# A change to a kernel

A Trainium2 kernel in raw Bass. Each change is traced through the code before it is run; then its result is given, and at the end why.

## The inputs

From the reference program:

~~~python
D_MODEL = 2048
BATCH = 1
SEQ = 256
DEPTH = 2
W_CONV = D_MODEL // 2
HEAD_DIM = 64
N_Q_HEADS = (D_MODEL // 2) // HEAD_DIM
N_KV_HEADS = N_Q_HEADS // 4
GQA_GROUP = N_Q_HEADS // N_KV_HEADS
W_ATT = N_Q_HEADS * HEAD_DIM
W_KV = N_KV_HEADS * HEAD_DIM
W_MIX = W_CONV + W_ATT
IN_SPLITS = [W_CONV, W_CONV, W_CONV, W_ATT, W_KV, W_KV, W_ATT]
W_IN = sum(IN_SPLITS)
CONV_WIDTH = 31
CONV_PAD = CONV_WIDTH // 2
WINDOW = 128
BLK = 128
NUM_BUCKETS = 32
MAX_DISTANCE = 128
PLE_DIM = 256
EPS = 1e-6
NEG = -1e30
DEPTH_2 = 1
D_MIX = D_MODEL
RWKV_HEAD = 64
RWKV_WIDTH = D_MIX // 2
RWKV_HEADS = RWKV_WIDTH // RWKV_HEAD
DECAY_LORA = 64
AAA_LORA = 64
GATE_LORA = 160
GN_EPS = 64e-5
QK_NOPE = 128
QK_ROPE = 64
V_HEAD = 128
MLA_WIDTH = D_MIX - RWKV_WIDTH
MLA_HEADS = MLA_WIDTH // V_HEAD
Q_LORA = 512
KV_LORA = 512
ROPE_THETA = 10000.0
Q_BLOCK = 128
D_FF = 5632
CONV_W = 3
NORM_EPS = 1e-6
NEG_INF = -1e30
D_IN = sum(IN_SPLITS_2)
_drawn_inputs = setup_inputs
def setup_inputs(seed=0):
    out = dict(first_inputs(seed))
    for name, value in second_inputs(seed + 1).items():
        if name != "x":
            out[name + "_2"] = value
    return out
def setup_inputs(seed=0):
    import zlib
    import numpy as np
    out = dict(_drawn_inputs(seed))
    spreads = {}
    factors = {'norm_g': 4.811,
     'conv_b': 3.686,
     'cln_g': 6.134,
     'cln_b': 7.198,
     'sink': 8.0,
     'pe_g': 3.612,
     'rwkv_w2_2': 32.399,
     'rwkv_k_k_2': 15.575,
     'rwkv_gn_w_2': 11.149,
     'rwkv_gn_b_2': 31.183,
     'mla_q_norm_g_2': 8.0,
     'mla_kv_norm_g_2': 5.586,
     'ffn_conv_b_2': 19.193,
     'rwkv_k_a_2': 3.38,
     'ffn_norm_g_2': 5.172}
    for name, (base, spread) in spreads.items():
        noise = np.random.default_rng([zlib.crc32(name.encode()), seed]).standard_normal(out[name].shape)
        drawn = base * np.exp(spread * noise) if base else spread * noise
        out[name] = jnp.asarray(drawn.astype(out[name].dtype))
    for name, factor in factors.items():
        out[name] = (out[name] * factor).astype(out[name].dtype)
    return out
~~~

## The kernel

This version passes the check below. Parts that the changes do not touch are left out, as marked.

~~~python
import numpy as np
from contextlib import ExitStack
import concourse.bass as bass
from concourse import mybir
F32 = mybir.dt.float32
F32R = mybir.dt.float32r
I32 = mybir.dt.int32
ALU = mybir.AluOpType
ACT = mybir.ActivationFunctionType
AX = mybir.AxisListType
P = 128
D = 2048
T = 256
KB = D // P
DEPTH = 2
HEADS, KV_HEADS, DH = 16, 4, 64
TAPS, PAD = 31, 15
# ... lines 18 to 38 left out
    UNITS += [("out", _l, n) for n in range(16)] + [("pg", _l, n) for n in range(16)]
UNITS += [("in2", 0, n) for n in range(IN2_UNITS)]
UNITS += [("uq", 0, n) for n in range(3)] + [("ukv", 0, n) for n in range(4)] + [("out2", 0, n) for n in range(16)]
UNITS += [("gu", 0, n) for n in range(2 * FF_CHUNKS[0])] + [("down", 0, n) for n in range(2 * KB)]
UNITS += [("gu", 1, n) for n in range(2 * FF_CHUNKS[1])] + [("down", 1, n) for n in range(KB)]
NU = len(UNITS)
COLS = {}
def _cols():
    at = 0
    for l in range(DEPTH):
        for name, n in (("norm_g", KB), ("conv_w", CB * (TAPS + 1)), ("cln_g", CB), ("cln_b", CB), ("pe_g", KB)):
            COLS[name, l] = (at, n)
            at += n
    for name, n in (("final_g", KB), ("attn_g", KB), ("mu", IN2_UNITS), ("w0", RW_B), ("a0", RW_B), ("k_k", RW_B),
                    ("k_a", RW_B), ("r_k", RW_B), ("gn_w", RW_B), ("gn_b", RW_B), ("q_g", 4), ("kv_g", 4),
                    ("ffn_g", KB), ("ff_w", 3 * FF_KB), ("ff_b", FF_KB), ("final_g2", KB)):
        COLS[name, 0] = (at, n)
        at += n
    return at
NPAR = _cols()
class Sig:
    def __init__(self, ctx, nc, name):
        self.sem = ctx.enter_context(nc.semaphore(name))
        self.base = 0
    def __call__(self, n):
        return self.sem, self.base + n
    def passed(self, n):
        self.base += n
class Chain:
    def __init__(self, sig):
        self.sig, self.n, self.i, self.per, self.eng = sig, 0, 0, 0, None
    def start(self, eng):
        self.eng, self.n = eng, 0
        return self
    def end(self):
        self.sig.passed(self.n)
        self.n = 0
    def __call__(self, ins):
        ins.then_inc(self.sig.sem, 1)
        self.n += 1
        self.eng.wait_ge(self.sig.sem, self.sig.base + self.n + self.i * self.per)
    def loop(self, i, per):
        self.end()
        self.i, self.per = i, per
    def looped(self, times):
        assert self.n == self.per, (self.n, self.per)
        self.sig.passed(self.n * times)
        self.i = self.per = self.n = 0
def program(nc, xT, pT, weights, params, sinks, rel_bias, lora, positions, consts, onehot, band_mask, masks, inv_freq, table, chunk_mats, out):
    ctx = ExitStack()
    with ctx:
        word = 0
        def place(name, shape, dtype=F32, at=None):
            nonlocal word
            n = int(np.prod(shape[1:]))
            n = (n + 7) // 8 * 8
            if at is None:
                at, word = word, word + n
            assert 4 * (at + n) <= room, (name, at + n, room // 4)
            return nc.alloc_sbuf_tensor_at(name, list(shape), dtype, offset=base + 4 * at)
        base = (nc.sbuf_base + 31) // 32 * 32
        room = (nc.sbuf_usable_end - base - 512) // 32 * 32
        ctx.enter_context(nc.sbuf_tensor("slab", [P, room // 4], F32))
        raw = place("raw", [P, RING, UNIT])
        low = place("low", [P, RING, UNIT], F32R, at=0)
        whi = place("whi", [P, RING, UNIT], F32R)
        hT = place("hT", [P, KB, T])
        ident = place("ident", [P, P])
        ones = place("ones", [P, P])
        head_ones = place("head_ones", [P, P])
        par = place("par", [P, NPAR])
        sink_b = place("sink_b", [P, DEPTH * HEADS])
        word_rows = word
        rs = place("rs", [P, T])
        ssq = place("ssq", [P, T])
        sq = place("sq", [P, T])
        t0 = place("t0", [P, T + 8])
        t1 = place("t1", [P, T + 8])
# ... lines 117 to 125 stand in the diff
        opnd = [place("opA", [P, KB, 2 * T], F32R), place("opB", [P, KB, 2 * T], F32R)]
        arena = word
        arena_n = room // 4 - arena
        ps = ctx.enter_context(nc.psum_tensor("ps", [P, 8, 512], F32))
        def par_of(name, l=0):
            at, n = COLS[name, l]
            return par[:, at:at + n]
        def sig(name):
            return Sig(ctx, nc, name)
        loaded = sig("loaded")
        raw_in = [sig(f"raw_in{r}") for r in range(RING)]
        hi_done, lo_done, mm_done, ev_done = sig("hi_done"), sig("lo_done"), sig("mm_done"), sig("ev_done")
        dve_chain, act_chain, pool_chain = Chain(sig("dve_step")), Chain(sig("act_step")), Chain(sig("pool_step"))
        h_new, hi_new, sq_done = sig("h_new"), sig("hi_new"), sig("sq_done")
        stat_in, stat_mm, stat_ms, stat_rt, rs_done = (sig(n) for n in ("stat_in", "stat_mm", "stat_ms", "stat_rt", "rs_done"))
        stored = sig("stored")
        def load_unit(sp, u, x=None):
            r = u % RING
            sp.dma_start(raw[:, r, :], weights[u if x is None else x, :, :]).then_inc(raw_in[r].sem, 16)
        def spread(x, n, at=1):
            dims = [list(d) for d in x.ap]
            return bass.AP(tensor=x.tensor, offset=x.offset, ap=dims[:at] + [[0, n]] + dims[at:])
        def wlo(s, a=0, b=UNIT):
            return low[:, s, a:b]
        def sp_unit(sp, u0, j, i=0):
            sp.wait_ge(mm_done.sem, 4 * i + (u0 + j + 1))
            load_unit(sp, u0 + j + RING, None if isinstance(i, int) and i == 0 else 4 * i + (u0 + j + RING))
        def act_split(act, u0, j, i=0):
            v = u0 + j + LEAD
            act.wait_ge(raw_in[v % RING].sem, 16 * i + 16 * (v // RING + 1))
            act.activation(whi[:, v % RING, :], raw[:, v % RING, :], ACT.Copy).then_inc(hi_done.sem, 1)
        def dve_split(v_, u0, j, i=0, width=UNIT):
            v = u0 + j + LEAD
            v_.wait_ge(hi_done.sem, 4 * i + (v + 1))
            v_.tensor_tensor(wlo(v % RING, 0, width), raw[:, v % RING, 0:width], whi[:, v % RING, 0:width].bitcast(F32),
                             ALU.subtract).then_inc(lo_done.sem, 1)
        def pool_split(pool, u0, j, i=0):
            v = u0 + j + LEAD
            pool.wait_ge(hi_done.sem, 4 * i + (v + 1))
            pool.tensor_tensor(wlo(v % RING), raw[:, v % RING, :], whi[:, v % RING, :].bitcast(F32),
                               ALU.subtract).then_inc(lo_done.sem, 1)
        def products(pe, u, dst, w0, op, k, start, stop):
            s = u % RING
            pe.matmul(dst, whi[:, s, w0:w0 + P], op[:, k, 0:T], start=start, stop=False)
            pe.matmul(dst, whi[:, s, w0:w0 + P], op[:, k, T:2 * T], start=False, stop=False)
            return pe.matmul(dst, wlo(s, w0, w0 + P), op[:, k, 0:T], start=False, stop=stop)
        def pe_unit(pe, u0, j, i, op, kb=KB, k0=0, start=True, stop=True, bank=None, need=1):
            u = u0 + j
            pe.wait_ge(lo_done.sem, 4 * i + (u + 1))
            if need == 1 or start:
                pe.wait_ge(ev_done.sem, 4 * i + (u + 2 - need))
            b = u % 2 if bank is None else bank
            for k in range(kb):
                mm = products(pe, u, ps[:, b, 0:T], k * P, op, k0 + k, start and k == 0, stop and k == kb - 1)
            mm.then_inc(mm_done.sem, 1)
        def units(eng, u0, n, body, chain=None, per=0, first=0):
            turns = n // 4
            if turns > 1:
                with eng.Fori(0, turns) as i:
                    if chain:
                        chain.loop(i, per)
                    for j in range(4):
                        body(j, i, j)
                if chain:
                    chain.looped(turns)
                done = 4 * turns
            else:
                done = 0
            for m in range(done, n):
                body(m, 0, m)
        par_in = sig("par_in")
        x_in = [sig(f"x_in{q}") for q in range(4)]
        table_mm, table_sb, table_out = sig("table_mm"), sig("table_sb"), sig("table_out")
        sq_in = sig("sq_in")
        sqs = [place(f"sqs{x}", [P, KB, T], at=area + x * KB * 2 * T) for x in range(2)]
        rb = place("rb", [BUCKETS, HEADS], at=arena)
        oh = place("oh", [BUCKETS, 512], at=arena + 16)
# ... lines 203 to 212 left out
        with nc.Block() as block:
# ... lines 214 to 247 left out
            def _(v):
                v.memset(small[:, 0:1], 0.0).then_inc(ev_done.sem, 2)
# ... lines 250 to 276 left out
        def stat_dve(v, bank=7):
# ... lines 278 to 280 left out
            v.reciprocal(rs[:, :], sq[:, :]).then_inc(rs_done.sem, 1)
# ... lines 282 to 288 left out
        a_in = place("a_in", [P, CB, T + 2 * PAD], at=arena)
        y_ln = place("y_ln", [P, CB, T], at=arena + CB * (T + 2 * PAD))
        U = place("U", [P, 28, T], at=arena + CB * (T + 2 * PAD) + CB * T)
# ... lines 292 to 307 left out
        def ln_v(v, m, op):
# ... lines 309 to 311 left out
            if m == 2:
                v.wait_ge(*ln_mm(1))
                v.tensor_scalar(t0[:, 0:T], ps[:, 2, 0:T], -1.0 / (CB * P), None, ALU.mult).then_inc(ln_dve.sem, 1)
                v.wait_ge(*ln_dve(3))
                v.tensor_tensor(y_ln[:, :, :], y_ln[:, :, :], spread(t0[:, 0:T], CB), ALU.add).then_inc(ln_dve.sem, 1)
            if m == 4:
                v.wait_ge(*ln_mm(2))
                v.tensor_scalar(t1[:, 0:T], ps[:, 3, 0:T], 1.0 / (CB * P), EPS, ALU.mult, ALU.add).then_inc(ln_dve.sem, 1)
                v.wait_ge(*ln_act(3))
                v.reciprocal(t1[:, 0:T], t2[:, 0:T]).then_inc(ln_dve.sem, 1)
                v.wait_ge(*ln_dve(6))
                v.tensor_tensor(y_ln[:, :, :], y_ln[:, :, :], spread(t1[:, 0:T], CB), ALU.mult).then_inc(ln_dve.sem, 1)
            if m == 6:
                v.wait_ge(*ln_act(3 + CB))
                v.wait_ge(*ln_act(4 + CB))
                v.scalar_tensor_tensor(y_ln[:, :, :], sq8, 1.0, y_ln[:, :, :], ALU.add, ALU.mult).then_inc(ln_dve.sem, 1)
                v.wait_ge(*ln_dve(8))
                v.scalar_tensor_tensor(y_ln[:, :, :], y_ln[:, :, :], 0.25, az, ALU.mult, ALU.mult).then_inc(ln_dve.sem, 1)
                v.wait_ge(*ln_dve(9))
            if m == 7:
                v.wait_ge(*ln_act(5 + CB))
                v.tensor_tensor(op[:, 0:CB, T:2 * T], y_ln[:, :, :], op[:, 0:CB, 0:T].bitcast(F32), ALU.subtract)
        def ln_a(act, m, op, l):
            g, b = par_of("cln_g", l), par_of("cln_b", l)
            if m == 0:
                act.wait_ge(*ln_dve(1))
                act.activation(sq8, az, ACT.Tanh, scale=0.5).then_inc(ln_act.sem, 1)
            if m == 3:
                act.wait_ge(*ln_dve(4))
                act.activation(sq8, y_ln[:, :, :], ACT.Square).then_inc(ln_act.sem, 1)
            if m == 4:
                act.wait_ge(*ln_dve(5))
                act.activation(t2[:, 0:T], t1[:, 0:T], ACT.Sqrt).then_inc(ln_act.sem, 1)
            if m == 5:
                act.wait_ge(*ln_dve(7))
                for c in range(CB):
                    act.activation(y_ln[:, c, :], y_ln[:, c, :], ACT.Identity, scale=g[:, c:c + 1], bias=b[:, c:c + 1]).then_inc(ln_act.sem, 1)
                act.wait_ge(*ln_act(3 + CB))
                act.wait_ge(*ln_mm(2))
                act.activation(sq8, y_ln[:, :, :], ACT.Tanh, scale=0.5).then_inc(ln_act.sem, 1)
            if m == 6:
                act.wait_ge(*table_out(16))
                act.wait_ge(*ln_dve(9))
                act.activation(op[:, 0:CB, 0:T], y_ln[:, :, :], ACT.Copy).then_inc(ln_act.sem, 1)
        def phase_in(l, u0, op, nxt):
            conv_w = par_of("conv_w", l).rearrange("p (c k) -> p c k", k=TAPS + 1)
            with nc.Block() as block:
                @block.sync
                def _(sp):
                    units(sp, u0, 44, lambda j, i, m: sp_unit(sp, u0, j, i))
                    sp.wait_ge(*table_out(16))
                @block.scalar
                def _(act):
                    stat_act(act)
                    def glu(j, i, m):
                        act_split(act, u0, j, i)
                        if j % 2:
                            act.wait_ge(ev_done.sem, 4 * i + (u0 + j + 3))
                            act.activation(t2[:, 0:T], t1[:, 0:T], ACT.Tanh, scale=0.5).then_inc(tanh_out.sem, 1)
                    units(act, u0, 16, glu)
                    units(act, u0 + 16, 20, lambda j, i, m: act_split(act, u0 + 16, j, i))
                    for m in range(8):
                        act_split(act, u0 + 36, m)
                        ln_a(act, m, nxt, l)
                @block.vector
                def _(v):
                    link = dve_chain.start(v)
                    link(v.memset(a_in[:, :, :], 0.0))
                    stat_dve(v)
                    def conv(part, cc):
                        y = ps[:, 4 + cc % 2, 0:T]
                        k0 = sum(taps_in_part[:part])
                        for k in range(k0, k0 + taps_in_part[part]):
                            taps, w = a_in[:, cc, k:k + T], conv_w[:, cc, k:k + 1]
                            if k == 0:
                                link(v.tensor_scalar(y, taps, w, conv_w[:, cc, TAPS:TAPS + 1], ALU.mult, ALU.add))
                            elif k < TAPS - 1:
                                link(v.scalar_tensor_tensor(y, taps, w, y, ALU.mult, ALU.add))
                            else:
                                link(v.scalar_tensor_tensor(y_ln[:, cc, :], taps, w, y, ALU.mult, ALU.add))
                    val = ps[:, 6, 0:T]
                    for m in range(44):
                        u = u0 + m
                        v.wait_ge(mm_done.sem, u + 1)
# ... lines 396 to 404 stand in the diff
                            conv(m % 4, m // 4 - 1)
                        if m < 16 and m % 2:
                            v.wait_ge(*tanh_out(m // 2 + 1))
                            link(v.scalar_tensor_tensor(a_in[:, m // 2, PAD:PAD + T], t2[:, 0:T], 1.0, val, ALU.add, ALU.mult))
                        if m == 35:
                            v.memset(small[:, 4:5], 0.0).then_inc(ln_dve.sem, 1)
                        if m >= 36:
                            ln_v(v, m - 36, nxt)
                    link.end()
                @block.tensor
                def _(pe):
                    if l:
                        stat_pe(pe)
                    units(pe, u0, 36, lambda j, i, m: pe_unit(pe, u0, j, i, op))
                    for m in range(36, 44):
                        pe_unit(pe, u0, m, 0, op)
                        ln_pe(pe, m - 36)
                @block.gpsimd
                def _(pool):
                    units(pool, u0, 44, lambda j, i, m: pool_split(pool, u0, j, i))
            tanh_out.passed(8)
            ln_mm.passed(2)
            ln_dve.passed(9)
            ln_act.passed(5 + CB)
            stat_passed()
        sm = place("sm", [P, 2, 4, T], at=arena)
        v_tok = place("v_tok", [P, 2, KV_HEADS * DH], at=arena + CB * (T + 2 * PAD))
        bias_t = place("bias_t", [P, 3, 2, BAND], at=arena + CB * (T + 2 * PAD) + 2 * KV_HEADS * DH)
        assert 2 * KV_HEADS * DH + 6 * BAND <= 2 * CB * T, "the attention's buffers lie over those of the conv branch"
        att_probsT = [place(f"probsT{x}", [P, 2, 8, P], at=area + x * KB * 2 * T) for x in range(2)]
        att_keysT = [place(f"keysT{x}", [P, KV_HEADS, T], at=area + x * KB * 2 * T + 16 * P) for x in range(2)]
        att_norm = [place(f"att_norm{x}", [P, 2, 2, P], at=area + x * KB * 2 * T + 16 * P + KV_HEADS * T) for x in range(2)]
        att = {n: sig("att_" + n) for n in ("keys", "vT", "vtok", "gate", "gated", "scores", "biased", "exps", "probsT", "probsT_read",
                                             "out", "normed", "outT", "mixed", "hi", "lo", "bias_used")}
        bias_in = [sig(f"bias_in{x}") for x in range(3)]
        p_ins = [place(f"p_in{x}", [P, PE_KB, T], at=area + x * KB * 2 * T + KB * T) for x in range(2)]
        p_hls = [place(f"p_hl{x}", [P, PE_KB, 2 * T], F32R, at=area + x * KB * 2 * T + KB * T + PE_KB * T) for x in range(2)]
        p_loaded, p_hi, e_got, e_half = (sig(n) for n in ("p_loaded", "p_hi", "e_got", "e_half"))
        def phase_attention(l, op):
            q, k, vv, bz = U[:, 8:16, :], U[:, 16:18, :], U[:, 18:20, :], U[:, 20:28, :]
            pairs = HEADS // 2
            sink = sink_b[:, l * HEADS:(l + 1) * HEADS]
            gate_t = a_in[:, :, 0:T]
            probsT, keysT, o_norm = att_probsT[l % 2], att_keysT[l % 2], att_norm[l % 2]
            mixed_t = (t0, t1)
            p_in, p_hl = p_ins[l % 2], p_hls[l % 2]
            with nc.Block() as block:
                @block.sync
                def _(sp):
                    sp.dma_start(p_in[:, :, :], pT[l, :, :, :].rearrange("k p t -> p k t")).then_inc(p_loaded.sem, 16)
                    for hp in range(pairs):
                        if hp >= 3:
                            sp.wait_ge(*att["bias_used"](hp - 2))
                        row = table[2 * hp:2 * hp + 2, :, :]
                        toeplitz = bass.AP(tensor=row.tensor, offset=row.offset + P - 1, ap=[[511, P], [512 * P, 2], [1, BAND]])
                        sp.dma_start(bias_t[:, hp % 3, :, :], toeplitz).then_inc(bias_in[hp % 3].sem, 16)
                @block.scalar
                def _(act):
                    def exps(hp):
                        s = st[:, hp % 3, :]
                        act.wait_ge(*att["biased"](hp + 1))
                        for x in range(4):
                            act.activation(sm[:, hp % 2, x, :], sm[:, hp % 2, x, :], ACT.Exp, bias=s[:, 4 + x:5 + x], accum_out=s[:, 12 + x:13 + x])
                        act.activation(s[:, 16:20], s[:, 8:12], ACT.Exp).then_inc(att["exps"].sem, 1)
                    for j in range(KV_HEADS):
                        for e in range(2):
                            act.activation(keysT[DH * e:DH * e + DH, j, :], k[DH * (j % 2):DH * (j % 2) + DH, j // 2, :], ACT.Copy).then_inc(att["keys"].sem, 1)
                    act.activation(gate_t, bz, ACT.Tanh, scale=0.5).then_inc(att["gate"].sem, 1)
                    act.wait_ge(*p_loaded(16))
                    act.activation(p_hl[:, :, 0:T], p_in[:, :, :], ACT.Copy).then_inc(p_hi.sem, 1)
                    exps(0)
                    for n in range(pairs + 2):
                        if n + 1 < pairs:
                            exps(n + 1)
                        if n < pairs:
                            act.wait_ge(*att["probsT"](n + 1))
                            if n >= 2:
# ... lines 482 to 488 left out
                def _(v):
# ... lines 490 to 495 left out
                    def biased(hp):
# ... lines 497 to 501 left out
                        for e in range(2):
                            for qb in range(2):
                                x = 2 * e + qb
                                ins = v.scalar_tensor_tensor(sm[:, hp % 2, x, :], ps[:, b + e, qb * T:qb * T + T], DH ** -0.5,
# ... lines 506 to 514 left out
                    def normed(hp):
# ... lines 516 to 524 left out
                        v.tensor_tensor(dst, o, spread(s[:, 24:28].rearrange("p (e q) -> p e q", e=2), DH, 3), ALU.mult).then_inc(att["normed"].sem, 1)
# ... lines 526 to 548 left out
                def _(pe):
                    def scores(hp):
                        if hp >= 3:
                            pe.wait_ge(*att["probsT_read"](hp - 2))
                        for e in range(2):
                            r = slice(DH * e, DH * e + DH)
# ... lines 555 to 565 left out
                    for n in range(pairs + 2):
# ... lines 567 to 575 left out
                        if 1 <= n <= pairs:
# ... lines 577 to 582 left out
                            for x in range(4):
                                for kb in range(2):
                                    mm = pe.matmul(ps[:, 6 + hp % 2, x * DH:x * DH + DH], probsT[:, hp % 2, 2 * x + kb, :],
                                                   v_tok[:, kb, DH * (hp // 2):DH * (hp // 2) + DH], start=kb == 0, stop=kb == 1)
# ... lines 587 to 613 left out
        def phase_pe(l, u0):
            sq_, p_hl = sqs[l % 2], p_hls[l % 2]
            with nc.Block() as block:
# ... lines 617 to 627 left out
                def _(v):
# ... lines 629 to 633 left out
                    v.memset(small[:, 1:2], 0.0).then_inc(ev_done.sem, 2)
# ... lines 635 to 661 left out
        def phase_residual(u0, op, nxt, gain=None, gated=False, per_block=1, kb=KB, e_gain=None):
# ... lines 663 to 668 left out
            with nc.Block() as block:
# ... lines 670 to 673 left out
                def _(act):
                    if e_gain is not None:
                        stat_act(act)
                    def body(j, i, m):
                        if not isinstance(i, int) or u0 + m + LEAD < NU:
                            act_split(act, u0, j, i)
                        if gated:
# ... lines 681 to 683 left out
                            act.activation(t1[:, 0:T], ps[:, (u0 + j) % 2, 0:T], ACT.Tanh, scale=0.5).then_inc(ev_done.sem, 1)
# ... lines 685 to 689 left out
                def _(v):
# ... lines 691 to 693 left out
                    def body(j, i, m):
# ... lines 695 to 697 left out
                        if (j + 1) % per_block == 0:
                            c = i * (4 // per_block) + j // per_block if not isinstance(i, int) else m // per_block
                            if e_gain is not None:
                                v.scalar_tensor_tensor(e_raw[:, c, :], e_raw[:, c, :], e_gain[:, c, :], rs[:, :], ALU.mult, ALU.mult)
                            if gated:
                                v.wait_ge(ev_done.sem, 4 * i + (u + 3))
                                link(v.scalar_tensor_tensor(t2[:, 0:T], t1[:, 0:T], 1.0, e_raw[:, c, :], ALU.add, ALU.mult))
                                residual_step(v, link, c, t2[:, 0:T], nxt, gain)
                            else:
                                v.wait_ge(mm_done.sem, 4 * i + (u + 1))
                                residual_step(v, link, c, ps[:, (u // per_block) % 2, 0:T], nxt, gain)
                                v.memset(small[:, 1:2], 0.0).then_inc(ev_done.sem, per_block)
# ... lines 710 to 730 left out
        def phase_between(nxt):
            g, ag = par_of("final_g"), par_of("attn_g")
            with nc.Block() as block:
# ... lines 734 to 746 left out
                def _(v):
                    stat_dve(v)
                    for c in range(KB + 2):
                        if c < KB:
                            v.scalar_tensor_tensor(hT[:, c, :], hT[:, c, :], g[:, c:c + 1], rs[:, :], ALU.mult, ALU.mult).then_inc(h_new.sem, 1)
# ... lines 752 to 760 left out
        def phase_in2(u0, op):
            mu = par_of("mu").rearrange("p (c o) -> p c o", o=1)
            with nc.Block() as block:
# ... lines 764 to 771 left out
                def _(v):
                    link = dve_chain.start(v)
                    link(v.memset(t0[:, 0:1], 0.0))
                    stat_dve(v)
                    def body(j, i, m):
# ... lines 777 to 779 left out
                        v.tensor_tensor(t0[:, 1:T + 1], ps[:, u % 2, 0:T], rs[:, :], ALU.mult).then_inc(ev_done.sem, 1)
                        v.wait_ge(ev_done.sem, 4 * i + (u + 3))
                        link(v.tensor_tensor(t1[:, 0:T], t0[:, 0:T], t0[:, 1:T + 1], ALU.subtract))
                        c = 4 * i + j if not isinstance(i, int) else m
                        link(v.scalar_tensor_tensor(uS[:, c, :], t1[:, 0:T], mu[:, c, :], t0[:, 1:T + 1], ALU.mult, ALU.add))
# ... lines 785 to 832 left out
        at = [half_a]
# ... lines 834 to 855 left out
        def phase_up(u0):
            with nc.Block() as block:
# ... lines 858 to 897 left out
                def _(v):
# ... lines 899 to 929 left out
                    v.memset(small[:, 1:2], 0.0).then_inc(ev_done.sem, 7)
# ... lines 931 to 1111 left out
                @block.tensor
                def _(pe):
                    pe.wait_ge(*rw_a(1))
                    head_sums(pe, tmp4)
                    pe.wait_ge(*rw_v(2))
                    pe.wait_ge(*rw_g(1))
                    head_sums(pe, tmp7)
                @block.scalar
                def _(act):
                    act.wait_ge(*rw_v(1))
                    act.activation(tmp4, kk, ACT.Square).then_inc(rw_a.sem, 1)
                    for n in range(RW_B):
                        ins = act.activation(tmp7[:, n, :], a_gate[:, n, :], ACT.Identity, scale=par_of("k_a")[:, n:n + 1], bias=half_b[:, n:n + 1])
                    ins.then_inc(rw_a.sem, 1)
                    act.wait_ge(*rw_v(2))
                    act.activation(tmp5, tmp5, ACT.Ln).then_inc(rw_a.sem, 1)
                    act.wait_ge(*rw_a(3))
                    act.activation(tmp5, tmp5, ACT.Exp, scale=-0.5).then_inc(rw_a.sem, 1)
                    act.wait_ge(*rw_v(3))
                    act.activation(tmp4, cs, ACT.Exp).then_inc(rw_a.sem, 1)
                    act.activation(lw, lw, ACT.Exp).then_inc(rw_a.sem, 1)
                    act.wait_ge(*rw_a(5))
                    act.activation(cs, cs, ACT.Exp, scale=-1.0).then_inc(rw_a.sem, 1)
                @block.gpsimd
                def _(pool):
                    pool.wait_ge(*rw_v(4))
                    pool.tensor_tensor(tmp7, r_, k_, ALU.mult).then_inc(rw_gs.sem, 1)
                    pool.wait_ge(*rw_gs(1))
                    pool.tensor_tensor(tmp7, tmp7, per_channel("r_k"), ALU.mult).then_inc(rw_g.sem, 1)
                    pool.wait_ge(*rw_v(5))
                    pool.wait_ge(*rw_r(1))
                    for sc in range(2):
                        chunk_end(pool, 1, k_, sc)
                @block.vector
                def _(v):
                    link = dve_chain.start(v)
                    link(v.memset(reset[:, :], 1.0))
                    v.tensor_scalar(half_b[:, 0:RW_B], par_of("k_a"), -1.0, 1.0, ALU.mult, ALU.add)
                    v.tensor_tensor(kk, k_, per_channel("k_k"), ALU.mult).then_inc(rw_v.sem, 1)
                    link(v.memset(reset[:, 0:T:CH], 0.0))
                    for n in range(RW_B):
                        ins = v.tensor_tensor_scan(cs[:, n, :], reset[:, :], lw[:, n, :], 0.0, ALU.mult, ALU.add)
                    link(ins)
                    v.wait_ge(*rw_p(1))
                    v.tensor_scalar(tmp5, sums, 1e-24, None, ALU.max).then_inc(rw_v.sem, 1)
                    v.tensor_tensor(lw, cs, lw, ALU.subtract).then_inc(rw_v.sem, 1)
                    v.wait_ge(*rw_a(2))
                    v.tensor_tensor(k_, k_, tmp7, ALU.mult).then_inc(rw_v.sem, 1)
                    v.wait_ge(*rw_a(4))
                    link(v.tensor_tensor(kk, kk, tmp5, ALU.mult))
                    link(v.tensor_tensor(a_gate, kk, a_gate, ALU.mult))
                    v.wait_ge(*rw_a(5))
                    link(v.tensor_copy(pc[:, :, :], chunked(tmp4)[:, :, :, CH - 1]))
                    v.wait_ge(*rw_gs(1))
                    v.wait_ge(*rw_a(7))
                    v.tensor_tensor(k_, k_, cs, ALU.mult).then_inc(rw_v.sem, 1)
                    link(v.tensor_tensor(a_gate, a_gate, cs, ALU.mult))
                    v.tensor_tensor(r_, r_, tmp4, ALU.mult).then_inc(rw_r.sem, 1)
                    v.wait_ge(*rw_r(1))
                    for sc in range(2):
                        chunk_end(v, 0, a_gate, sc)
                    link(v.scalar_tensor_tensor(kk, kk, -1.0, lw, ALU.mult, ALU.mult))
                    v.wait_ge(*rw_p(2))
                    link(v.tensor_tensor(lw, sums, v_, ALU.mult))
                    link.end()
            rw_a.passed(7)
            rw_v.passed(5)
            rw_p.passed(2)
            rw_g.passed(1)
            rw_gs.passed(1)
            rw_r.passed(1)
        rw_g, rw_gs, rw_r = sig("rwkv_bonus"), sig("rwkv_rk"), sig("rwkv_r")
        def chunk_end(eng, x, src, sc):
            dst = chunk_ends[:, :, sc, x, :].rearrange("p b (c t) -> p b c t", t=CH)
            eng.tensor_tensor(dst, chunked(src)[:, :, 4 * sc:4 * sc + 4, :], spread(pc[:, :, :], CH, 3)[:, :, 4 * sc:4 * sc + 4, :], ALU.mult)
        chunk_ends = place("chunk_ends", [P, RW_B, 2, 2, P], at=area + 4 * RW_B * T)
        lower = place("lower", [P, 32, P], at=area + 6 * RW_B * T)
        inst = place("inst", [P, CH, CH], at=rest0 + 336)
        sol = place("sol", [P, CH, CH], at=rest0 + 336 + 1024)
        prod = place("prod", [P, CH * CH], at=word_rows)
        msk = place("msk", [P, 4, P], at=word_small)
        eye2 = place("eye2", [P, DH], at=word_small + 512)
        lab_in, lab_p, lab_v, swap = sig("lab_in"), sig("lab_p"), sig("lab_v"), sig("swap")
        def phase_solve():
            with nc.Block() as block:
                @block.sync
                def _(sp):
                    sp.dma_start(msk[:, :, :], masks[:, 0:4, :]).then_inc(lab_in.sem, 16)
                    sp.dma_start(eye2[:, :], masks[:, 5, 0:DH]).then_inc(lab_in.sem, 16)
                    sp.wait_ge(*lab_v(8))
                    for c in range(4):
                        sp.dma_start(chunk_mats[32 * c:32 * c + 32, :, :].rearrange("i s t -> s i t"),
                                     lower[32 * c:32 * c + 32, :, 32 * c:32 * c + 32]).then_inc(swap.sem, 16)
                    sp.wait_ge(*swap(64))
                    sp.dma_start(inst[:, :, :], chunk_mats).then_inc(swap.sem, 16)
                    sp.wait_ge(*lab_v(9))
                    sp.dma_start(chunk_mats, sol[:, :, :]).then_inc(swap.sem, 16)
                    sp.wait_ge(*swap(96))
                    for c in range(4):
                        sp.dma_start(lower[32 * c:32 * c + 32, :, 32 * c:32 * c + 32],
                                     chunk_mats[32 * c:32 * c + 32, :, :].rearrange("i s t -> s i t")).then_inc(swap.sem, 16)
                    sp.wait_ge(*swap(160))
                @block.tensor
                def _(pe):
                    for n in range(16):
                        pair, sc = n // 2, n % 2
                        b = 2 + 2 * (n // 2 % 2)
                        if n % 2 == 0 and n >= 4:
                            pe.wait_ge(*lab_v(n // 2 - 1))
                        for h in range(2):
                            r = slice(DH * h, DH * h + DH)
                            t = slice(sc * P, sc * P + P)
                            mm = pe.matmul(ps[:, b + h, sc * P:sc * P + P], a_gate[r, pair, t], kk[r, pair, t], start=True, stop=True)
                        if n % 2:
                            mm.then_inc(lab_p.sem, 1)
                    pe.wait_ge(*lab_v(9))
                    for n in range(WARM):
                        pe.matmul(ps[:, 7, 0:P], ones[:, :], ident[:, :], start=True, stop=True)
                @block.vector
                def _(v):
                    link = dve_chain.start(v)
                    v.memset(sol[:, :, :], 0.0)
                    v.wait_ge(*lab_in(32))
                    for pair in range(RW_B):
                        v.wait_ge(*lab_p(pair + 1))
                        b = 2 + 2 * (pair % 2)
                        for h in range(2):
                            dst = lower[:, 4 * pair + h:4 * pair + h + 3:2, :]
                            ins = v.tensor_tensor(dst, ps[:, b + h, 0:T].rearrange("p (s t) -> p s t", s=2), spread(msk[:, 0, :], 2), ALU.mult)
                        ins.then_inc(lab_v.sem, 1)
                    v.wait_ge(*lab_v(8))
                    link(v.memset(sol[:, :, :].rearrange("p s t -> p (s t)")[:, 0:CH * CH:CH + 1], 1.0))
                    v.wait_ge(*swap(80))
                    for t in range(1, CH):
                        p3 = prod[:, 0:t * t].rearrange("p (j s) -> p j s", s=t)
                        link(v.tensor_tensor(p3, sol[:, 0:t, 0:t], spread(inst[:, 0:t, t], t), ALU.mult))
                        ins = v.tensor_reduce(sol[:, 0:t, t], p3, axis=AX.X, op=ALU.add)
                        if t == CH - 1:
                            ins.then_inc(lab_v.sem, 1)
                        else:
                            link(ins)
                    link.end()
            for s, n in ((lab_in, 32), (lab_p, 8), (lab_v, 9), (swap, 160)):
                s.passed(n)
        stage0 = rest0 + 80
        tokA = place("tokA", [P, 2, 2, P], at=stage0)
        tokV = place("tokV", [P, 2, P], at=stage0 + 512)
        aq = place("aq", [P, 2, 2, P], at=stage0 + 768)
        scm = place("scm", [P, 2, 2, 3, P], at=stage0 + 1280)
        wi = {n: sig("within_" + n) for n in ("tok", "tok_read", "sc", "masked", "G", "G_read", "aq", "aq_read", "ry", "ry_read", "mn", "mn_read")}
        def phase_within():
            items = [(pair, sc) for pair in range(RW_B) for sc in range(2)]
            with nc.Block() as block:
                @block.tensor
                def _(pe):
                    def transposed(n):
                        pair, sc = items[n]
                        t = slice(sc * P, sc * P + P)
                        if n:
                            pe.wait_ge(*wi["tok_read"](n))
                        for x, src in enumerate((kk[:, pair, t], v_[:, pair, t], chunk_ends[:, pair, sc, 0, :], chunk_ends[:, pair, sc, 1, :])):
                            mm = pe.transpose(ps[:, 2, x * P:x * P + P], src, ident[:, :])
                        mm.then_inc(wi["tok"].sem, 1)
                    def scores(n):
# ... lines 1276 to 1279 left out
                        for h in range(2):
                            r = slice(DH * h, DH * h + DH)
# ... lines 1282 to 1287 left out
                    for n, (pair, sc) in enumerate(items):
# ... lines 1289 to 1293 left out
                        for h in range(2):
                            mm = pe.matmul(ps[:, 5, DH * h:DH * h + DH], scm[:, y, h, 1, :], tokV[:, y, DH * h:DH * h + DH], start=True, stop=True)
# ... lines 1296 to 1305 left out
                        for h in range(2):
                            o = slice(DH * h, DH * h + DH)
                            pe.matmul(ps[o, 5, 0:P], aq[:, y, h, 0:DH], scm[:, y, h, 0, :], start=True, stop=True)
                            pe.matmul(ps[o, 5, 3 * P:4 * P], aq[:, y, h, DH:P], scm[:, y, h, 0, :], start=True, stop=False)
                            mm = pe.matmul(ps[o, 5, 3 * P:4 * P], tokV[:, y, DH * h:DH * h + DH], scm[:, y, h, 2, :], start=False, stop=True)
                        mm.then_inc(wi["ry"].sem, 1)
                        for half in range(2):
                            if n:
                                pe.wait_ge(*wi["mn_read"](2 * n - 1 + half))
                            for c in (2 * half, 2 * half + 1):
                                s = slice(CH * c, CH * c + CH)
                                for h in range(2):
                                    o, q = slice(DH * h, DH * h + DH), slice(DH * h, DH * h + DH)
                                    bend, kend = (chunk_ends[s, pair, sc, x, q] for x in range(2))
                                    b = 6 * half + c % 2
                                    pe.matmul(ps[o, b, 0:DH], aq[s, y, h, 0:DH], bend, start=True, stop=True)
                                    pe.matmul(ps[o, b, DH:P], bend, aq[s, y, h, DH:P], start=True, stop=False)
                                    mm = pe.matmul(ps[o, b, DH:P], kend, tokV[s, y, q], start=False, stop=True)
                            mm.then_inc(wi["mn"].sem, 1)
                @block.scalar
                def _(act):
                    def tokens_read(n):
# ... lines 1328 to 1332 left out
                        act.activation(tokA[:, y, :, 0:DH], ps[:, 2, 0:P].rearrange("p (h d) -> p h d", h=2), ACT.Copy)
# ... lines 1334 to 1336 left out
                    for n, (pair, sc) in enumerate(items):
                        y = n % 2
                        act.wait_ge(*wi["G"](n + 1))
                        act.activation(tokA[:, y, :, DH:P], ps[:, 5, 0:P].rearrange("p (h d) -> p h d", h=2), ACT.Copy).then_inc(wi["G_read"].sem, 1)
# ... lines 1341 to 1345 left out
                def _(v):
                    def masked(n):
# ... lines 1348 to 1350 left out
                        v.tensor_tensor(scm[:, n % 2, :, :, :], ps[:, 3:5, 0:3 * P].rearrange("p h (x t) -> p h x t", x=3), spread(msk[:, 1:4, :], 2),
                                        ALU.mult).then_inc(wi["masked"].sem, 1)
                    masked(0)
                    for n, (pair, sc) in enumerate(items):
# ... lines 1355 to 1360 left out
                        for half in range(2):
                            v.wait_ge(*wi["mn"](2 * n + half + 1))
                            for c in (2 * half, 2 * half + 1):
                                v.scalar_tensor_tensor(step_m[:, pair, sc, c, :], eye2[:, :], pc[:, pair, 4 * sc + c:4 * sc + c + 1], ps[:, 6 * half + c % 2, 0:DH],
                                                       ALU.mult, ALU.add)
                                ins = v.tensor_copy(held[:, c, :], ps[:, 6 * half + c % 2, DH:P])
# ... lines 1367 to 1373 left out
        held = place("held", [P, 4, DH], at=word_rows)
        step_m = place("step_m", [P, RW_B, 2, 4, DH], at=area + 6 * RW_B * T)
        step_n = place("step_n", [P, RW_B, 2, 4, DH], at=area + 4 * RW_B * T)
        state = place("state", [P, 2, RW_B, DH], at=stage0)
        ch = {n: sig("chain_" + n) for n in ("state", "next", "y", "y_read")}
        def phase_chain():
            with nc.Block() as block:
                @block.tensor
                def _(pe):
                    for c in range(1, NCH):
# ... lines 1384 to 1386 left out
                        for todo in ("next", "y"):
                            if todo == "next" and c == NCH - 1:
                                continue
                            for pair in range(RW_B):
                                for h in range(2):
                                    r = slice(DH * h, DH * h + DH)
                                    s = state[r, c % 2, pair, :]
                                    if todo == "next":
                                        mm = pe.matmul(ps[r, 2 + h, pair * DH:pair * DH + DH], step_m[r, pair, c // 4, c % 4, :], s, start=True, stop=True)
# ... lines 1396 to 1399 left out
                def _(v):
                    v.tensor_copy(state[:, 1, :, :], step_n[:, :, 0, 0, :]).then_inc(ch["state"].sem, 1)
                    for c in range(1, NCH):
                        if c < NCH - 1:
                            v.wait_ge(*ch["next"](c))
                            for h in range(2):
                                r = slice(DH * h, DH * h + DH)
# ... lines 1407 to 1410 left out
                        for h in range(2):
                            r = slice(DH * h, DH * h + DH)
# ... lines 1413 to 1417 left out
        def phase_norm(op):
            y, rstd, sq_ = kk, tmp5, tmp4
            with nc.Block() as block:
# ... lines 1421 to 1445 left out
                def _(v):
                    link = dve_chain.start(v)
                    v.wait_ge(*rw_p(1))
                    v.scalar_tensor_tensor(y, sums, -1.0 / DH, y, ALU.mult, ALU.add).then_inc(rw_v.sem, 1)
                    v.wait_ge(*rw_p(2))
                    v.tensor_scalar(rstd, sums, 1.0 / DH, GN_EPS, ALU.mult, ALU.add).then_inc(rw_v.sem, 1)
# ... lines 1452 to 1464 left out
        def phase_ffn_up(u0, blocks, c0, op, stats):
# ... lines 1466 to 1468 left out
            with nc.Block() as block:
# ... lines 1470 to 1483 left out
                def _(v):
                    link = dve_chain.start(v)
                    link(v.memset(t0[:, 0:2], 0.0))
                    if stats:
                        stat_dve(v)
                    def body(j, i, m):
# ... lines 1490 to 1493 left out
                        if j % 2 == 0:
                            v.tensor_tensor(t0[:, 2:T + 2], ps[:, u % 2, 0:T], rs[:, :], ALU.mult).then_inc(ev_done.sem, 1)
                            v.wait_ge(ev_done.sem, 4 * i + (u + 3))
                            link(v.tensor_scalar(t1[:, 0:T], t0[:, 2:T + 2], ff_w[:, c + c0, 2:3], ff_b[:, c + c0, :], ALU.mult, ALU.add))
                            link(v.scalar_tensor_tensor(t1[:, 0:T], t0[:, 1:T + 1], ff_w[:, c + c0, 1:2], t1[:, 0:T], ALU.mult, ALU.add))
                            v.scalar_tensor_tensor(t1[:, 0:T], t0[:, 0:T], ff_w[:, c + c0, 0:1], t1[:, 0:T], ALU.mult, ALU.add).then_inc(ff_t.sem, 1)
                        else:
                            v.scalar_tensor_tensor(t3[:, 0:T], ps[:, u % 2, 0:T], 0.5, rs[:, :], ALU.mult, ALU.mult).then_inc(ev_done.sem, 1)
# ... lines 1502 to 1517 left out
        def phase_out():
            g = par_of("final_g2")
            with nc.Block() as block:
# ... lines 1521 to 1527 left out
                def _(v):
                    stat_dve(v)
                    for c in range(KB):
                        v.scalar_tensor_tensor(hT[:, c, :], hT[:, c, :], g[:, c:c + 1], rs[:, :], ALU.mult, ALU.mult).then_inc(h_new.sem, 1)
# ... lines 1532 to 1593 left out
def _lay_out(x):
    units = np.zeros((NU, P, UNIT), np.float32)
    at = 0
# ... lines 1597 to 1600 left out
    for l in range(DEPTH):
        t = _tiles(x["w_in"][l], KB)
        val, glu, az, q, k, v, bz = np.split(t, [8, 16, 24, 32, 34, 36])
        put(np.stack([val, glu], 1).reshape(16, P, UNIT))
# ... lines 1605 to 1635 left out
    for l in range(DEPTH):
# ... lines 1637 to 1639 left out
        col("conv_w", l, w.reshape(TAPS + 1, CB, P).transpose(2, 1, 0))
# ... lines 1641 to 1655 left out
    consts[2, :DH, :DH] = consts[2, DH:, DH:] = 1.0
# ... lines 1657 to 1671 left out
def _masks():
# ... lines 1673 to 1680 left out
    m[:DH, 5, :DH] = m[DH:, 5, :DH] = np.eye(DH)
# ... lines 1682 to 1695 left out
~~~

## The check

Each version is built for the chip and then run in the instruction-level simulator with its race detector on. The run must end, and the outputs must be finite and agree with the reference within bounds. A version can fail by a data race, a semaphore race, a deadlock, NaN or inf, wrong values, a read of memory that it has not written, or a refusal by the build. The simulator fills memory that was never written with NaN and refuses most reads of bytes that still belong to an earlier tile. The race detector takes semaphore waits and drains, with what follows from them, as order. Queue order serves between TensorE's matmuls and transposes, except in the row-tile case below; on another engine it does not order a compute instruction's write after an earlier compute instruction's read, whatever the distance. It also counts as data races, when nothing orders them, two engines on one PSUM bank and 32-partition quadrant, reads included; two matmuls from different row tiles of one tiling mode into one bank and quadrant; and two Pool instructions in which different Q7 cores both read or both write the same 16 partitions, the cores being counted from each operand's start partition. A wait on an engine's compute instruction covers its earlier compute instructions. Most reads of SBUF or PSUM bytes last written under another tensor's name are refused, padding included.

## Change 1, to the kernel above

~~~diff
--- before.py
+++ after.py
@@ -117,9 +117,6 @@
         t2 = place("t2", [P, T + 8])
         t3 = place("t3", [P, T + 8])
         word_small = word
-        a_cur = place("a_cur", [P, T + 2 * PAD])
-        y_cur = place("y_cur", [P, T])
-        w_cur = place("w_cur", [P, TAPS + 1])
         small = place("small", [P, 8])
         st = place("st", [P, 3, 32])
         area = word
@@ -396,9 +393,7 @@
                         if m >= 16:
                             v.tensor_tensor(U[:, m - 16, :], ps[:, u % 2, 0:T], rs[:, :], ALU.mult).then_inc(ev_done.sem, 1)
                         elif m % 2 == 0:
-                            v.tensor_tensor(t0[:, 0:T], ps[:, u % 2, 0:T], rs[:, :], ALU.mult).then_inc(ev_done.sem, 1)
-                            v.wait_ge(ev_done.sem, u + 3)
-                            link(v.tensor_scalar(val, t0[:, 0:T], 0.5, None, ALU.mult))
+                            v.scalar_tensor_tensor(val, ps[:, u % 2, 0:T], 0.5, rs[:, :], ALU.mult, ALU.mult).then_inc(ev_done.sem, 1)
                         else:
                             v.tensor_tensor(t1[:, 0:T], ps[:, u % 2, 0:T], rs[:, :], ALU.mult).then_inc(ev_done.sem, 1)
                         if 4 <= m < 36:
~~~

### Trace

1. Hunk by hunk.
   - Hunk 1 deletes the placements `a_cur`, `y_cur` and `w_cur`, which stood directly after `word_small = word`. It moves `small`, `st`, `area`, `opnd`, `arena` and everything placed relative to them.
   - Hunk 2, in `phase_in` for even m < 16, replaces a DVE write of `t0`, a wait on `ev_done` at u + 3 and a linked `tensor_scalar` into `val` (PSUM bank 6). A single `scalar_tensor_tensor` from bank u % 2 and `rs` into `val` now carries the `ev_done` increment.

2. Sizes removed, with `place` rounding to 8 words. `a_cur` is 256 + 30 = 286, so 288. `y_cur` is 256. `w_cur` is 32. The sum is 576 words. Before, `small` began at word_small + 576. Now `small` is at +0 to +8, `st` (3 * 32 = 96) at +8 to +104, and `area` starts at +104. Space shrinks, so no limit is at risk. No printed line still reads the three names.

3. Question: does anything else use the freed 576 words? Two placements do: `msk = place("msk", [P, 4, P], at=word_small)` and `eye2 = place("eye2", [P, DH], at=word_small + 512)`. `msk` takes 512 words, +0 to +512; `eye2` takes 64, +512 to +576. Together they filled exactly the removed buffers. Now `msk` covers `small`, `st` and area + 0 to 408, and `eye2` covers area + 408 to 472. `place` with `at` asserts only the upper limit, so the build accepts the overlap.

4. Does the overlap with `small` and `st` hurt? Printed `small` writes are memsets that carry increments, and no printed line reads `small`. `st` serves `phase_attention`, which uses it before `phase_solve` loads the masks. The printed solve and within code writes neither. On these bytes alone nothing printed breaks.

5. What lies at area + 0 to 472 while the masks are live? With RW_B = 8 (1024 channels over 128) a block of RW_B * T is 2048 words. `opA` is 16 * 512 = 8192 words, blocks 0 to 3 from `area`. `chunk_ends` is at area + 4 * RW_B * T (blocks 4, 5) and `lower` at + 6 * RW_B * T (blocks 6, 7). The recurrence scratch thus starts above `opA`, leaving blocks 0 to 3 to something else. The chunk ends are written only after `v.wait_ge(*rw_r(1))`, the read of `tmp4`, which suits `tmp4` in block 4 and `tmp5`, `tmp7` in later blocks.

6. Which tensors need four blocks that survive? `kk`, `a_gate`, `lw` and others of [P, 8, 256] are live into the solve: PE reads `a_gate[r, pair, t]` and `kk[r, pair, t]`, `phase_within` transposes `kk` and `v_`, and `phase_norm` uses `y = kk`. The lines placing them are left out, so which one starts at `area` is not printed.

7. Consequence if such a tensor lies there: SP issues `sp.dma_start(msk[:, :, :], masks[:, 0:4, :])` at the start of `phase_solve` with no wait. It replaces the first 408 words of that tensor on every partition, and `eye2` the next 64. Later reads of pair 0 and part of pair 1 (256 words per pair) find bytes last written as `msk` or `eye2`. That read is refused. A PE read in the same block could also be unordered with the DMA. If only a not-yet-written operand occupied that place, the masks would survive by luck.

8. Hunk 2, legality: `scalar_tensor_tensor` has one PSUM tensor input, `rs` in SBUF and an fp32 PSUM output. The Trainium skill's PSUM page allows one PSUM tensor input and 4-byte writes for VectorE, so it is legal. The value (x * 0.5) * rs equals 0.5 * (x * rs), the halving being exact.

9. Hunk 2, ordering: `val` is no longer linked. At m = 1 DVE waits `tanh_out(1)`; ACT issued that tanh after `ev_done` ≥ u0 + 4. The start adds 2, so m = 0 brings u0 + 3 and m = 1 brings u0 + 4; the count covers the `val` write. At m = 15 the same holds with u0 + 18. The next `val` write, at m = 2, follows the linked read at m = 1. `conv` uses banks 4 and 5, not 6. `dve_chain` counts its own calls, so the dropped link leaves no constant wrong.

10. Weighing: hunk 2 closes. Hunk 1 removes the reservation of memory that `msk` and `eye2` use by address. The live recurrence state at the start of `area` is probable, not proven by printed lines. The forecast is a refused read of bytes that now belong to the masks; a race with the unwaited DMA is second.

Verdict before the run: it reads memory that it has not written, or goes out of bounds (chance of passing: 20 in 100).

### Result

The version read memory that it had not written, or went out of bounds.

~~~text
RuntimeError: Attempt to read data for sbuf tensor lw_245 (id: 67) accessed memory that's potentially conflicting with
  - msk_262 (line 98, 
~~~

## Trying a fix

Steps 3 and 7 found this fault: `lw_245` (id 67) is the live tensor read, and `msk_262`, with the cut message's line 98, is the placement at `word_small` whose load covers it. Restoring only a 576-word reservation also covers `eye2`.

~~~diff
--- before.py
+++ after.py
@@ -118,4 +118,5 @@
         t3 = place("t3", [P, T + 8])
         word_small = word
+        word += 4 * P + DH
         small = place("small", [P, 8])
         st = place("st", [P, 3, 32])
~~~

The line advances `word` by 512 + 64 = 576, exactly what `msk` and `eye2` take, so `small`, `area` and every later offset return to those of the passing kernel. The three unused names stay deleted and no space total grows beyond that kernel. The remaining risk is the new unlinked `val` write, hidden so far only if its check comes later; its wait through `tanh_out` appears to cover it. Chance of passing: 91 in 100.

The patched version passed the check.

The run confirms that 576 reserved words close the refused read; the patched version was not run on a chip. The patch cures the fault and adds no order. It gives up the freed space, but keeps the three names deleted and the merged `val` write. One reading is wrong: line 98 is `return nc.alloc_sbuf_tensor_at(...)` inside `place`, through which every placement passes, not the `msk` placement at `word_small`.

## Why change 1 failed

The rule, from the check, refuses most reads of SBUF or PSUM bytes last written under another tensor's name. Before the change, `a_cur`, `y_cur` and `w_cur` were unused but held the words that `msk` and `eye2` take by address, so no live tensor lay under the masks.

A chip would likely be harmed: the mask load would really overwrite `lw` values needed later. Not run.

The trace in hindsight. Step 3 decided it: it found that `msk` and `eye2` live by address in the removed 576 words, and steps 5 to 7 carried that to live recurrence data at `area`.

Steps 5 to 7 rested on left-out lines: which tensor starts at `area` was a guess, with `lw` among the candidates. The result settles that `lw` lay under `msk`. The patched version keeps hunk 2 of the change and passes, which bears out steps 8 and 9.

To carry over. When a change deletes buffers that look unused from a hand-made layout, look for other tensors placed by `at=` on that address range and recompute what those words hold after everything behind them has moved.
